# A change to a kernel

A Trainium2 kernel in raw Bass. Each change is traced through the code before it is run; then its result is given, and at the end why.

## The inputs

From the reference program:

~~~python
D_MODEL = 1024
BATCH = 1
SEQ = 256
DEPTH = 1
GRID_W = 64
CTX_LEN = 256
NORM_EPS = 1e-6
N_MOD = 6
NA_HEADS = 16
NA_HEAD_DIM = 64
NA_WIDTH = NA_HEADS * NA_HEAD_DIM
NA_KH = 8
NA_KW = 16
ROPE_BASE = 10000.0
SSD_WIDTH = 2 * D_MODEL
SSD_HEAD_DIM = 64
SSD_HEADS = SSD_WIDTH // SSD_HEAD_DIM
SSD_GROUPS = 4
SSD_STATE = 128
SSD_CONV = 5
SSD_CHUNK = 128
SSD_XBC = SSD_WIDTH + 2 * SSD_GROUPS * SSD_STATE
N_EXPERTS = 16
EXPERT_FF = 2048
EC_CAPACITY_FACTOR = 2
IN_COLS = 3 * NA_WIDTH + SSD_WIDTH + SSD_XBC + 2 * SSD_HEADS + 2 * D_MODEL
DEPTH_2 = 2
HEAD_DIM = 64
A_HEADS = 4
A_VDIM = 2 * HEAD_DIM
B_HEADS = 8
B_BRANCHES = ((128, 1), (512, 4), (2048, 16))
B_BLOCK = 128
C_HEADS = 16
C_Q_RANK = 384
C_KV_RANK = 256
C_NOPE = 64
C_ROPE = 32
C_VDIM = 64
C_SCALE = (C_NOPE + C_ROPE) ** -0.5
IDX_HEADS = 8
IDX_DIM = 64
IDX_ROPE = 32
TOPK_MAX = 256
Q_BLOCK = 128
D_FF = 4 * D_MODEL
PLE_DIM = 256
ROPE_THETA = 10000.0
EPS = 1e-6
N_EVEN = (DEPTH_2 + 1) // 2
F32 = jnp.float32
def setup_inputs(seed=0):
    out = dict(first_inputs(seed))
    for name, value in second_inputs(seed + 1).items():
        if name != "x":
            out[name + "_2"] = value
    return out
def setup_inputs(seed=0):
    import zlib
    import numpy as np
    out = dict(_drawn_inputs(seed))
    spreads = {}
    factors = {'norm_post_ffn': 3.268,
     'na_rpb': 7.136,
     'ssd_d_skip': 4.442,
     'g_cq_2': 2.743,
     'g_ckv_2': 5.435}
    for name, (base, spread) in spreads.items():
        noise = np.random.default_rng([zlib.crc32(name.encode()), seed]).standard_normal(out[name].shape)
        drawn = base * np.exp(spread * noise) if base else spread * noise
        out[name] = jnp.asarray(drawn.astype(out[name].dtype))
    for name, factor in factors.items():
        out[name] = (out[name] * factor).astype(out[name].dtype)
    return out
~~~

## The kernel

This version passes the check below. Parts that the changes do not touch are left out, as marked.

~~~python
from contextlib import ExitStack
import numpy as np
import concourse.bass as bass
from concourse import mybir
F32 = mybir.dt.float32
F32R = mybir.dt.float32r
ALU = mybir.AluOpType
ACT = mybir.ActivationFunctionType
AX = mybir.AxisListType
P = 128
L = 256
TT = L // P
D = 1024
KT = D // P
EPS = 1e-6
NEG = -1e30
HD = 64
# ... lines 18 to 21 left out
SSD_W, SSD_HEADS, SSD_G, SSD_N, CONV = 2048, 32, 4, 128, 5
GB = SSD_W // SSD_G // P
GH = SSD_HEADS // SSD_G
NE, FF, CAP = 16, 2048, 32
A_HEADS, B_HEADS = 4, 8
C_HEADS, CQ, CKV, CROPE, CNOPE = 16, 384, 256, 32, 64
# ... lines 28 to 31 left out
SKIP0 = 4 * SSD_HEADS + 4 * HD
BIASES = 5
ADA_FIRST, ADA_SET = 4, 4
LAM_INIT = 0.2
# ... lines 36 to 47 left out
def constants():
# ... lines 49 to 76 left out
    turned = np.concatenate([cr[0][:32], cr[1][:32]])
# ... lines 78 to 97 left out
def layouts(v):
# ... lines 99 to 110 left out
    pc = [col(a["b_ada"][0])] + [col(a["norm_" + n][0]) for n in ("pre_mix", "post_mix", "pre_ffn", "post_ffn")]
# ... lines 112 to 127 left out
    bias = np.where(ok[None], a["na_rpb"][0][:, dr, dc], f(NEG)).astype(f)
# ... lines 129 to 132 left out
    for n, c0, c1, kt, width in (("qk", 0, 2 * D, KT, 256), ("v", 2 * D, z0, 4, 512), ("z", z0, x0, KT, 256), ("x", x0, bc0, KT, 256),
                                 ("bc", bc0, dt0, KT, SSD_N), ("dt", dt0, dt0 + 2 * SSD_HEADS, KT, 2 * SSD_HEADS),
                                 ("g", dt0 + 2 * SSD_HEADS, w.shape[1], KT, 256)):
# ... lines 136 to 143 left out
    for n, kt, width in (("mlp_in", KT, 256), ("mlp_out", 4, 512), ("ple_proj", 2, D)):
# ... lines 145 to 163 left out
def build(nc, d, out):
    es = ExitStack()
    with es:
# ... lines 167 to 179 left out
        late = sb("late", [P, 4 * D])
# ... lines 181 to 188 left out
        heads = sb("heads", [P, SKIP0 + SSD_HEADS])
# ... lines 190 to 195 left out
        lam = sb("lam", [P, 8])
        sT = sb("sT", [P, KT, 32 + 2 * (ADA_SET - 1)])
        small = sb("small", [P, 64])
        epsc = sb("epsc", [P, 1])
        bank = [es.enter_context(nc.psum_tensor(f"bank{i}", [P, 512], F32)) for i in range(8)]
# ... lines 201 to 206 left out
        def pc(name, i, n=1):
            return pcol[:, PCOL[name] + i:PCOL[name] + i + n]
        ident, ones = cm("ident"), cm("ones")
# ... lines 210 to 229 left out
        gemm_ready, gemm_freed = sem("gemm_ready"), sem("gemm_freed")
# ... lines 231 to 240 left out
        raw_ready, swap_ready, swap_freed, rope_done = (sem(n) for n in (
            "raw_ready", "swap_ready", "swap_freed", "rope_done"))
        bias_in = [sem(f"bias_in{i}") for i in range(BIASES)]
        att_scores, att_biased, att_exp, att_probs, att_turned, att_copied, att_out, att_stored = (sem(n) for n in (
            "att_scores", "att_biased", "att_exp", "att_probs", "att_turned", "att_copied", "att_out", "att_stored"))
        counts = {}
        def stepper(eng, s):
            def link(ins):
                counts[id(s)] = counts.get(id(s), 0) + 1
                ins.then_inc(s, 1)
                eng.wait_ge(s, counts[id(s)])
# ... lines 252 to 262 left out
        GROUP, groups = {}, 0
# ... lines 264 to 272 left out
        SPLIT = []
# ... lines 274 to 325 left out
        FIRST_EXPERT, EXPERT_KEPT = len(chunks), 8
# ... lines 327 to 372 left out
        def split_upper(act, name):
            c = CHUNK[name]
            act.wait_ge(slot_full[c % SLOTS], slot_count(c))
            act.copy(halves_of(name, ring_parts)[1], halves_of(name, ring)[0]).then_inc(hi_made, 1)
        def split_lower(dve, name):
            lo, hi = halves_of(name, ring_parts)
            dve.wait_ge(hi_made, SPLIT.index(name) + 1)
            dve.tensor_tensor(lo, halves_of(name, ring)[0], hi, ALU.subtract).then_inc(lo_made, 1)
        PIECE = 512
        def split_lower_pool(pool, name):
# ... lines 383 to 386 left out
            for c in range(0, kt * n, PIECE):
                ins = pool.tensor_tensor(lo[:, c:c + PIECE], whole[:, c:c + PIECE], hi[:, c:c + PIECE], ALU.subtract)
            ins.then_inc(lo_made, 1)
# ... lines 390 to 398 left out
        def product3(pe, out, a, b, start, stop):
            pe.matmul(out, a[0], b[0], start=start, stop=False)
            pe.matmul(out, a[0], b[1], start=False, stop=False)
            return pe.matmul(out, a[1], b[0], start=False, stop=stop)
# ... lines 403 to 407 left out
        def feat_groups(pe, name, blocks, rows, t0, t1, first, n_groups, ready=None):
            for i in range(n_groups):
                n, block = first + i, blocks + i
                w = split_chunk(pe, name if name in CHUNK else f"{name}_{block // 2}")
                c = block % 2 * P
                if n >= 4:
                    pe.wait_ge(gemm_freed, n - 3)
                for k in range(KT):
                    if ready is not None and i == 0:
                        ready(pe, k)
# ... lines 418 to 423 stand in the diff
                for i in range(tiles):
                    n = first + i
# ... lines 426 to 432 stand in the diff
                if u == 0:
                    last.then_inc(chunk_used, 1)
        def feat_groups_whole(pe, name, blocks, act, t0, t1, first, n_groups):
            w = slot(name)
            wait_chunk(pe, name)
            kt = chunks[CHUNK[name]][1]
            for i in range(n_groups):
# ... lines 440 to 446 left out
        def token_groups_whole(pe, name, act, tiles, width, first):
# ... lines 448 to 450 left out
            for i in tiles:
# ... lines 452 to 454 left out
                for k in range(kt):
                    last = pe.matmul(bank[n % 4][:, 0:width], act[:, k, i * P:(i + 1) * P], w[:, k, 0:width],
                                     start=k == 0, stop=k == kt - 1)
                last.then_inc(gemm_ready, 1)
        def rows_product(pe, name, rows, before_last):
            for t in range(TT):
                for h in range(2):
# ... lines 462 to 466 left out
                    for k in range(KT):
                        last = pe.matmul(bank[4 + 2 * t + h][:, :], rows[:, k, t * P:(t + 1) * P], w[:, k, :], start=k == 0, stop=k == KT - 1)
                    last.then_inc(rows_ready, 1)
        def rows_product3(pe, name, rows, before_last, made):
# ... lines 471 to 489 left out
        hn_hi, hn_lo = (hn_parts[:, i, 0:KT, :] for i in range(2))
        def root_of_rows(act, halves, junk, c, done, squared=None, first=0):
# ... lines 492 to 502 left out
            act.activation(small[:, c + 3:c + 4], small[:, c + 1:c + 2], ACT.Sqrt, bias=small[:, c + 2:c + 3], scale=1.0 / D).then_inc(done, 1)
# ... lines 504 to 538 left out
        def turned_tile(dve, end, t, mul=None, parts=False, lower=None):
            link = stepper(dve, dve_step)
            lower = hn_lo if lower is None else lower
            for j in range(2):
# ... lines 543 to 545 left out
                if mul is None and parts:
                    hi, lo = (x[:, 4 * j:4 * j + 4, t * P:(t + 1) * P] for x in (hn_hi, gate_lo))
                    link(dve.tensor_copy(hi, src))
                    dve.tensor_tensor(lo, src, hi, ALU.subtract).then_inc(hn_made, 1)
# ... lines 550 to 558 left out
                for k in range(4):
                    i = 4 * j + k
                    ins = dve.scalar_tensor_tensor(lower[:, i, t * P:(t + 1) * P], src[:, k, :], mul[:, i:i + 1],
                                                   hn_hi[:, i, t * P:(t + 1) * P], ALU.mult, ALU.subtract)
                ins.then_inc(hn_made, 1)
# ... lines 564 to 584 left out
        def residual(dve, end, tmp, t):
# ... lines 586 to 590 left out
            for h in range(2):
                x = x_halves[t][h]
                dve.scalar_tensor_tensor(x, tmp[:, 2 * t + h, :], small[:, c:c + 1], x, ALU.mult, ALU.add).then_inc(x_done, 1)
# ... lines 594 to 632 left out
        def first_root(act, i):
            act.wait_ge(sq_done, 2 * i + 2)
            act.activation(small[:, 8 + 2 * i:10 + 2 * i], small[:, 2 * i:2 * i + 2], ACT.Sqrt, bias=epsc[:, :], scale=1.0 / D).then_inc(std_done, 1)
# ... lines 636 to 647 left out
        def upper_rows(act, i, k):
            act.activation(hT_hi[:, k, i * L:(i + 1) * L], (xT, cT)[i][:, k, :], ACT.Identity,
                           bias=(mod, modc)[i][:, k:k + 1], scale=mul1[:, i, k:k + 1]).then_inc(upper_made, 1)
# ... lines 651 to 658 left out
        def ada_act(act):
# ... lines 660 to 664 left out
            for t in range(TT):
                act.activation(xn_x[:, t, :], x_early[:, t, :], ACT.Square, accum_out=small[:, t:t + 1]).then_inc(sq_done, 1)
# ... lines 667 to 669 left out
            act.copy(hi[:, 0:1024], whole[:, 0:1024]).then_inc(first_halves, 1)
            act.copy(hi[:, 1024:2048], whole[:, 1024:2048]).then_inc(hi_made, 1)
# ... lines 672 to 677 left out
        def ctx_square(act, t):
            act.wait_ge(ctx_in, 16)
            act.activation(xn_c[:, t, :], ctx[:, t, :], ACT.Square, accum_out=small[:, 2 + t:3 + t]).then_inc(sq_done, 1)
        def take_ctx(act, g):
            act.wait_ge(tr_ready, 4 + g + 1)
            act.copy(cT[:, 2 * g:2 * g + 2, :], bank[6 + g % 2][:, :].rearrange("p (k l) -> p k l", k=2)).then_inc(ctx_taken, 1)
# ... lines 684 to 688 left out
        def ada_pool(pool):
# ... lines 690 to 692 left out
            for c in range(1024, 2048, PIECE):
                ins = pool.tensor_tensor(lo[:, c:c + PIECE], whole[:, c:c + PIECE], hi[:, c:c + PIECE], ALU.subtract)
            ins.then_inc(first_halves, 1)
# ... lines 696 to 729 left out
        def ada_dve(dve):
            link = stepper(dve, dve_step)
            dve.memset(epsc[:, :], EPS).then_inc(eps_pads_ready, 1)
# ... lines 733 to 745 left out
            dve.tensor_tensor(lo[:, 0:1024], halves_of("q0_0", ring)[0][:, 0:1024], hi[:, 0:1024], ALU.subtract).then_inc(lo_made, 1)
# ... lines 747 to 750 left out
            dve.scalar_tensor_tensor(mul1[:, 0, :], mod[:, 8:16], 1.0, pc("pre_mix", 0, 8), ALU.add, ALU.mult).then_inc(mul1_ready, 1)
# ... lines 752 to 759 left out
            dve.scalar_tensor_tensor(mul1[:, 1, :], modc[:, 8:16], 1.0, pc("pre_mix", 0, 8), ALU.add, ALU.mult).then_inc(mul1_ready, 1)
# ... lines 761 to 791 left out
        def grow_out(copy, eng, i):
            for h in range(2):
                eng.wait_ge(grow_ready, 2 * i + h + 1)
                copy(grow[:, 512 * h:512 * h + 512], bank[4 + h][:, :]).then_inc(grow_in, 1)
        rope_n = {"act": 0, "pe": 0, "dve": 0}
# ... lines 797 to 806 left out
        def rope_act(act, group, extra=None):
# ... lines 808 to 810 left out
            if n >= 2:
                act.wait_ge(rope_done, n - 1)
# ... lines 813 to 816 left out
            act.copy(raw[:, n % 2, :], gemm_bank(group)[:, 0:L]).then_inc(gemm_freed, 1)
# ... lines 818 to 824 left out
        def roped_groups(pe, name, rows, t1, swap, between, ready=None, extra={}):
            n = GROUP[name]
            for b in range(4):
                feat_groups(pe, name, b, rows, 0, t1, n + b, 1, ready if b == 0 else None)
# ... lines 829 to 832 left out
            between()
            rope_pe(pe, n + 3, swap)
        def rope_dve(dve, cos, sin, outs):
            link = stepper(dve, dve_step)
            n = rope_n["dve"]
            rope_n["dve"] += 1
            dve.wait_ge(swap_ready, n + 1)
            if n:
                dve.wait_ge(rope_done, n)
# ... lines 842 to 844 left out
            for i, (dst, p0, p1) in enumerate(outs):
                ins = dve.tensor_tensor(dst, rp[p0:p1, 0, :], rp[p0:p1, 1, :], ALU.add)
                if i < len(outs) - 1:
                    link(ins)
            ins.then_inc(rope_done, 1)
        AHEAD, TURN = 3, 4
        SCORES = (0, 1, 2, 7)
        SOFT = 4
        stat = sb("stat", [P, 3, SOFT])
        LEAST, TOTAL, SHARE = range(3)
        counted = {"sets": 0, "units": 0, "values": 0}
        class Attention:
            def __init__(self, units, parts, width, bias, scale, s, pr, turned, turned_banks, score_banks=SCORES):
                self.score_banks = score_banks
                self.units, self.parts, self.width, self.bias = units, parts, width, bias
                self.scale, self.s, self.pr, self.turned, self.turned_banks = scale, s, pr, turned, turned_banks
                self.sets, self.first = counted["sets"], counted["units"]
                counted["sets"] += units * parts
                counted["units"] += units
            def turned_bank(self, u):
                return bank[self.turned_banks[u % len(self.turned_banks)]]
            def score_bank(self, i):
# ... lines 867 to 897 stand in the diff
                A.before_bias(dve, i)
                u, w = i // A.parts, A.width(i // A.parts)
# ... lines 900 to 911 stand in the diff
                elif i % 2 == 0:
# ... lines 913 to 956 stand in the diff
            blk, qt, side = unit(u)
            return 2 * blk + side
        def head_values(A, v, PT, heads, causal, first, store, banks=(4, 5)):
            def value(pe, u):
                blk, qt, side = unit(u)
                if qt == 0 or side == 0:
                    return
                pe.wait_ge(att_copied, A.first + u + 1)
                if blk >= len(banks):
                    pe.wait_ge(att_stored, first // 2 + blk - len(banks) + 1)
                n = A.width(u) // P
                for k in range(n):
                    q0 = P if causal and k == 1 else 0
                    for s in range(2):
                        h = 2 * blk + s
                        last = pe.matmul(bank[banks[blk % len(banks)]][64 * s:64 * s + 64, q0:L], v[:, k, HD * h:HD * h + HD], PT[:, h % 3, k, q0:L],
                                         start=k == 0, stop=k == n - 1)
                last.then_inc(att_out, 1)
            def after(dve, u):
                blk, qt, side = unit(u)
                if qt == 0 or side == 0:
                    return
                dve.wait_ge(att_out, first // 2 + blk + 1)
                dve.tensor_copy(store(blk), bank[banks[blk % len(banks)]][:, 0:L]).then_inc(att_stored, 1)
            def turned_free(act, u):
                h = head_of(u)
                if h >= 3:
                    act.wait_ge(att_out, first // 2 + (h - 3) // 2 + 1)
            counted["values"] += heads
            return value, after, turned_free
# ... lines 987 to 993 left out
        s_na, pr_na, PT_na = r2.take(AHEAD, 512), r2.take(AHEAD, 512), r2.take(3, 4, L)
# ... lines 995 to 1017 left out
        def first_queries(pe):
            x = [t[:, :, 0:L] for t in hT]
            def add(w, b, k, i, first=False, last=False):
                return pe.matmul(bank[b][:, 0:L], w[:, k, b % 2 * P:b % 2 * P + P], x[i][:, k, :], start=first, stop=last,
                                 skip_group_check=True)
            def parts(name):
# ... lines 1024 to 1087 left out
        def first_half_pe(pe):
# ... lines 1089 to 1096 left out
            pe.wait_ge(rope_done, 8)
            pe.wait_ge(gemm_freed, GROUP["v0"] + 4)
        def first_half_act(act):
# ... lines 1100 to 1118 left out
            act.copy(ada_more[:, 0, :], bank[7][:, :]).then_inc(ada_copied, 1)
# ... lines 1120 to 1122 left out
        def take_values(act, hf):
            for i in range(4):
                g = GROUP[f"v{hf}"] + i
                act.wait_ge(gemm_ready, g + 1)
                act.copy(v_na[:, i, :], bank[g % 4][:, :]).then_inc(gemm_freed, 1)
# ... lines 1128 to 1260 left out
        def na_scores_of(hf):
            def scores(pe, u, b):
                blk, qt, side = unit(u)
                p = slice(64 * side, 64 * side + 64)
                return pe.matmul(b[:, :], q_halves[hf][p, blk, qt * P:(qt + 1) * P], kT_halves[hf][p, blk, :], start=True, stop=True)
# ... lines 1266 to 1295 left out
        av = free[:, 0:256].rearrange("p (t h) -> p t h", t=4)
# ... lines 1297 to 1429 left out
        def ssd_pool(pool):
            units = [n for n in SPLIT[SPLIT.index("xs1_0"):SPLIT.index("gates_7") + 1] if not n.startswith("z")]
# ... lines 1432 to 1467 left out
        def ssd_pe(pe):
# ... lines 1469 to 1479 left out
            def scores(g):
                pe.wait_ge(conv_silu, XB * g + XB)
                pe.wait_ge(xt_done, 5 * g + 4)
                for s in range(TT):
                    last = pe.matmul(bank[7][:, s * L:(s + 1) * L], conv[:, 4, 0, s * P:(s + 1) * P], convC, start=True, stop=True)
                last.then_inc(cb_ready, 1)
# ... lines 1486 to 1705 left out
        def ssd_dve(dve):
# ... lines 1707 to 1740 left out
            def weight(g, i):
# ... lines 1742 to 1750 left out
                for dr in range(2):
# ... lines 1752 to 1756 left out
                    else:
                        ins = dve.tensor_tensor(per_head(xw[:, dr, i - 2, :]), src, spread(wctx[:, i - 2, h]), ALU.mult)
                        ins.then_inc(xw_done, 1)
                if i >= 2:
                    dve.wait_ge(xw_done, 4 * g + 2 * (i - 1))
                    ins = dve.drain()
# ... lines 1763 to 1775 left out
            def add_carried(g):
                for dr in range(2):
                    for t in range(TT):
# ... lines 1779 to 1781 left out
                        ins = dve.tensor_tensor(yoff[:, t, :], yoff[:, t, :], yo2, ALU.add)
# ... lines 1783 to 1974 left out
        def route_exp(act, t):
            act.wait_ge(aff_max, t + 1)
            act.activation(aff[:, t, :], bank[t][:, 0:NE], ACT.Exp, bias=small[:, 26 + t:27 + t],
                           accum_out=small[:, 28 + t:29 + t]).then_inc(aff_exp, 1)
# ... lines 1979 to 2010 left out
        HALF = NE // 2
# ... lines 2012 to 2097 left out
        FE = FIRST_EXPERT
# ... lines 2099 to 2132 left out
        def expert_pe(pe, e, e2):
            first = type(e) is int and e == 0
            rows = xgT[:, HALF] if first else xg[:, e2]
# ... lines 2136 to 2283 left out
        def take_ple(act, l, i):
            t, h = i // 2, i % 2
            act.wait_ge(pp_ready, 4 * l + i + 1)
            act.copy(ppl[:, t, 512 * h:512 * h + 512], ple_bank(i)[:, :]).then_inc(pp_taken, 1)
# ... lines 2288 to 2328 left out
        def mlp_act(act, l):
            units = units_of(l)
            split_upper(act, units[SPLIT_EARLY])
            def round_hid(m):
                act.wait_ge(hid_squared, 2 * UPS * l + m + 1)
                act.copy(hid_hi[:, m, :], hid_s[:, m % HID_BUFS, :]).then_inc(hid_rounded, 1)
            for i in range(UPS):
                for m in (2 * i, 2 * i + 1):
# ... lines 2337 to 2340 left out
                    act.copy(hid_s[:, m % HID_BUFS, :], bank[n % 4][:, L:2 * L]).then_inc(hid_crossed, 1)
# ... lines 2342 to 2355 left out
        def mlp_dve(dve, l):
            units = units_of(l)
            dve.wait_ge(lo_made, SPLIT.index(units[SPLIT_EARLY]))
            split_lower(dve, units[SPLIT_EARLY])
            def lower_hid(m):
                dve.wait_ge(hid_rounded, 2 * UPS * l + m + 1)
                dve.tensor_tensor(hid_lo[:, m, :], hid_s[:, m % HID_BUFS, :], hid_hi[:, m, :], ALU.subtract).then_inc(hid_made, 1)
            for i in range(UPS):
                for m in (2 * i, 2 * i + 1):
# ... lines 2365 to 2367 left out
                    dve.tensor_tensor(s, s, bank[n % 4][:, 0:L], ALU.add).then_inc(gemm_freed, 1)
# ... lines 2369 to 2440 left out
        def ple_dve(dve, l):
            link = stepper(dve, dve_step)
            for t in range(TT):
                for h in range(2):
# ... lines 2445 to 2449 left out
                    dve.tensor_tensor(x, x, gterm[:, h, :], ALU.add).then_inc(x_done, 1)
# ... lines 2451 to 2463 left out
        v_ab = {t: r6.take(TT, 512) for t in "ab"}
        s_ab, pr_ab = r6.take(SOFT, L), r6.take(AHEAD, L)
        PT_a, PT_b = r6.take(2, TT, P), r6.take(3, TT, L)
        first_map = r6.take(L)
        oA, oA2 = r6.take(8, P), r6.take(8, P)
        obT = r6.take(KT, L)
        sub = r6.take(4, 8)
        lam_sub_sum, lam_sub_root, av_ready, av_stored, sub_done, sub_ready, sub_out = (sem(n) for n in (
            "lam_sub_sum", "lam_sub_root", "av_ready", "av_stored", "sub_done", "sub_ready", "sub_out"))
        causal_w = lambda qt: P * (qt + 1)
        def mask_of(m, qt):
            return masks[:, m, 0:P] if qt == 0 else masks[:, m, P:3 * P]
# ... lines 2476 to 2511 stand in the diff
                    if b % 2:
                        ab_split(split_lower, dve, f"{t}q_{b // 2}")
                for b in range(4):
                    rope_dve(dve, tb("ab_kc"), tb("ab_ks"), [(k_ab[t][:, b, :], 0, 128)])
                    if b % 2:
# ... lines 2517 to 2529 stand in the diff
                h, qt = u // 2, u % 2
                p = slice(64 * m, 64 * m + 64)
                return pe.matmul(b[:, 0:causal_w(qt)], q_ab["a"][p, h, qt * P:(qt + 1) * P], k_ab["a"][p, h, 0:causal_w(qt)],
                                 start=True, stop=True)
            def value_a(pe, u):
                h, qt = u // 2, u % 2
                pe.wait_ge(att_copied, AA.first + u + 1)
                if u >= 2:
                    pe.wait_ge(av_stored, u - 1)
                for k in range(qt + 1):
# ... lines 2540 to 2564 stand in the diff
            ple_products(pe, 0, ATTENTION)
        AB.values_first = counted["values"] - 8
        def ab_att_act(act):
# ... lines 2568 to 2577 stand in the diff
            link = stepper(dve, dve_step)
            dve.wait_ge(tab_in, 32)
# ... lines 2580 to 2599 stand in the diff
        tmp_o = ro.take(4, 512)
        r9 = Region(AFTER_N)
        cct = r9.take(TT, CW)
        krep = r9.take(TT, P)
        kirep = r9.take(TT, P)
        rot = r9.take(2, TT, 64)
        kiT = r9.take(L)
        assert r9.at >= AFTER_N + KT * L
# ... lines 2608 to 2620 left out
        s_c, pr_c, PT_c = r9.take(SOFT, L), r9.take(AHEAD, L), r9.take(3, TT, L)
# ... lines 2622 to 2626 left out
        AC = Attention(2 * C_HEADS, 1, lambda u: causal_w(unit(u)[1]), lambda u: bsel[:, unit(u)[1], 0:causal_w(unit(u)[1])], C_SCALE, lambda i: s_c[:, i % SOFT, :], pr_c,
                       lambda u: PT_c[:, head_of(u) % 3, 0:unit(u)[1] + 1, unit(u)[1] * P:unit(u)[1] * P + P], (3, 6), (1, 2, 7, 0))
        AC.together = 1
        AC.values_first = counted["values"]
        AC.hooks = head_values(AC, v_c, PT_c, C_HEADS, True, counted["values"], lambda blk: oTc[:, blk, :])
# ... lines 2632 to 2639 left out
        def c_pe(pe):
            rows = hn_hi, cin_lo
# ... lines 2642 to 2719 left out
            def scores(pe, u, b):
                h, qt = head_of(u), unit(u)[1]
                if qt == 0:
                    pe.wait_ge(q_rotated, h + 1)
                if u < 4:
                    pe.wait_ge(gemm_freed, GROUP["uq"] + C_HEADS - (3, 2, 2, 0)[u])
                return pe.matmul(b[:, 0:causal_w(qt)], q_c[:, h, qt * P:(qt + 1) * P], k_c[:, h, 0:causal_w(qt)], start=True, stop=True)
# ... lines 2727 to 2730 left out
        def c_act(act):
            link = stepper(act, act_step)
            junk = acc.rearrange("p t l -> p (t l)")
            def latent_root(t, j):
# ... lines 2735 to 2737 left out
                act.activation(stc[:, 4 + 2 * j + t:5 + 2 * j + t], stc[:, 2 * j + t:2 * j + t + 1], ACT.Sqrt, bias=epsc[:, :],
                               scale=1.0 / n).then_inc(c_std, 1)
            def round_latent(i):
                act.wait_ge(ct_ready, i + 1)
                gain = pc("cq", i) if i < 3 else pc("ckv", i - 3)
                act.activation(latT_hi[:, i, :], latent_bank(i)[:, 0:L], ACT.Copy, scale=gain).then_inc(lat_rounded, 1)
            for i, (c, t) in enumerate(((1, 0), (0, 0), (0, 1), (1, 1))):
# ... lines 2745 to 2747 left out
                act.copy(cct[:, t, 512 * c:512 * c + w], bank[n % 4][:, 0:w]).then_inc(gemm_freed, 1)
# ... lines 2749 to 2763 left out
            for n in range(2 * IDX_HEADS):
# ... lines 2765 to 2771 left out
                if n % 2:
# ... lines 2773 to 2776 left out
                    act.copy(k_c[64:128, 2 * b + 1, :], bank[g % 4][64:128, 0:L]).then_inc(gemm_freed, 1)
            split_upper(act, "uq_1")
            for i in range(4):
# ... lines 2780 to 2782 left out
                act.copy(v_c[:, t, 512 * h:512 * h + 512], bank[n % 4][:, :]).then_inc(gemm_freed, 1)
            split_upper(act, "uq_2")
            for h in range(C_HEADS):
# ... lines 2786 to 2789 left out
                act.copy(q_c[:, h, :], bank[n % 4][:, 0:L]).then_inc(gemm_freed, 1)
# ... lines 2791 to 2801 left out
        def c_dve(dve):
            link = stepper(dve, dve_step)
            def turned_block(i):
                b = latent_bank(i)
                dve.wait_ge(ct_ready, i + 1)
                if i < 5:
                    gain = pc("cq", i) if i < 3 else pc("ckv", i - 3)
                    dve.wait_ge(lat_rounded, ROUNDED_ROWS + i + 1)
                    ins = dve.scalar_tensor_tensor(latT_lo[:, i, :], b[:, 0:L], gain, latT_hi[:, i, :], ALU.mult, ALU.subtract)
                elif i == 6:
                    for odd in range(2):
                        p = slice(64 - 64 * odd, 128 - 64 * odd)
                        ins = dve.tensor_copy(k_c[p, odd:C_HEADS:2, :], b[p, 0:L].unsqueeze(1).broadcast_to([64, C_HEADS // 2, L]))
                        if not odd:
                            link(ins)
                else:
                    ins = dve.tensor_copy(kiT, b[:, 0:L])
# ... lines 2819 to 2888 left out
        def _(sp):
# ... lines 2890 to 2945 left out
            after = FE + EXPERT_KEPT * NE
# ... lines 2947 to 3065 left out
~~~

## The check

Each version is built for the chip and then run in the instruction-level simulator with its race detector on. The run must end, and the outputs must be finite and agree with the reference within bounds. A version can fail by a data race, a semaphore race, a deadlock, NaN or inf, wrong values, a read of memory that it has not written, or a refusal by the build. The simulator fills memory that was never written with NaN and refuses most reads of bytes that still belong to an earlier tile. The race detector takes semaphore waits and drains, with what follows from them, as order. Queue order serves between TensorE's matmuls and transposes, except in the row-tile case below; on another engine it does not order a compute instruction's write after an earlier compute instruction's read, whatever the distance. It also counts as data races, when nothing orders them, two engines on one PSUM bank and 32-partition quadrant, reads included; two matmuls from different row tiles of one tiling mode into one bank and quadrant; and two Pool instructions in which different Q7 cores both read or both write the same 16 partitions, the cores being counted from each operand's start partition. A wait on an engine's compute instruction covers its earlier compute instructions. Most reads of SBUF or PSUM bytes last written under another tensor's name are refused, padding included.

## Change 1, to the kernel above

~~~diff
--- before.py
+++ after.py
@@ -418,6 +418,9 @@
                     last = product3(pe, bank[n % 4][:, 0:t1 - t0], [x[:, k, c:c + P] for x in w], [x[:, k, t0:t1] for x in rows],
                                     k == 0, k == KT - 1)
                 last.then_inc(gemm_ready, 1)
+        def value_bank(n):
+            i = n - GROUP["bv"]
+            return bank[(3, 6)[i]] if i in (0, 1) else bank[n % 4]
         def token_groups(pe, name, rows, tiles, first):
             for u in range(2):
                 w = split_chunk(pe, f"{name}_{u}")
@@ -426,7 +429,7 @@
                     if u == 0 and n >= 4:
                         pe.wait_ge(gemm_freed, n - 3)
                     for k in range(4):
-                        last = product3(pe, bank[n % 4][:, :], [x[:, 4 * u + k, i * P:(i + 1) * P] for x in rows], [x[:, k, :] for x in w],
+                        last = product3(pe, value_bank(n)[:, :], [x[:, 4 * u + k, i * P:(i + 1) * P] for x in rows], [x[:, k, :] for x in w],
                                         u == 0 and k == 0, u == 1 and k == 3)
                     if u == 1:
                         last.then_inc(gemm_ready, 1)
@@ -867,31 +870,49 @@
                 return bank[self.score_banks[i % len(self.score_banks)]]
             before_bias = staticmethod(lambda dve, i: None)
             together = 2
+            follows = None
+            def pr_slot(self, u):
+                return (u + (self.follows.units if self.follows else 0)) % AHEAD
+            def pe_steps(self):
+                return self.units * self.parts + TURN + 2
+            def act_steps(self):
+                return self.units * self.parts + TURN
+            def dve_steps(self):
+                return self.units * self.parts + TURN + 5
+        def att_pe_step(pe, A, scores, value, between, step):
+            n = A.units * A.parts
+            if step in between:
+                between[step](pe)
+            if step < n and step % A.together == 0:
+                biased = step + A.together - len(A.score_banks)
+                if biased > 0 or A.follows:
+                    pe.wait_ge(att_biased, A.sets + biased)
+                for i in range(A.together):
+                    scores(pe, step + i, A.score_bank(step + i)).then_inc(att_scores, 1)
+            i = step - TURN - 2
+            if 0 <= i < n and i % A.parts == A.parts - 1:
+                value(pe, i // A.parts)
+            i = step - TURN
+            if 0 <= i < n and i % A.parts == A.parts - 1:
+                u = i // A.parts
+                pe.wait_ge(att_probs, A.first + u + 1)
+                back = len(A.turned_banks)
+                if u >= back or A.follows:
+                    pe.wait_ge(att_copied, A.first + u - back + 1)
+                for k in range(A.width(u) // P):
+                    last = pe.transpose(A.turned_bank(u)[:, k * P:(k + 1) * P], A.pr[:, A.pr_slot(u), k * P:(k + 1) * P], ident)
+                last.then_inc(att_turned, 1)
         def att_pe(pe, A, scores, value, between={}):
-            n = A.units * A.parts
-            for step in range(n + TURN + 2):
-                if step in between:
-                    between[step](pe)
-                if step < n and step % A.together == 0:
-                    biased = step + A.together - len(A.score_banks)
-                    if biased > 0:
-                        pe.wait_ge(att_biased, A.sets + biased)
-                    for i in range(A.together):
-                        scores(pe, step + i, A.score_bank(step + i)).then_inc(att_scores, 1)
-                i = step - TURN - 2
-                if 0 <= i < n and i % A.parts == A.parts - 1:
-                    value(pe, i // A.parts)
-                i = step - TURN
-                if 0 <= i < n and i % A.parts == A.parts - 1:
-                    u = i // A.parts
-                    pe.wait_ge(att_probs, A.first + u + 1)
-                    back = len(A.turned_banks)
-                    if u >= back:
-                        pe.wait_ge(att_copied, A.first + u - back + 1)
-                    for k in range(A.width(u) // P):
-                        last = pe.transpose(A.turned_bank(u)[:, k * P:(k + 1) * P], A.pr[:, u % AHEAD, k * P:(k + 1) * P], ident)
-                    last.then_inc(att_turned, 1)
-        def att_dve(dve, A, after, lam_of=None, between={}):
+            for step in range(A.pe_steps()):
+                att_pe_step(pe, A, scores, value, between, step)
+        def two_pe(pe, first, second):
+            late = first[0].units * first[0].parts
+            for step in range(late + second[0].pe_steps()):
+                if step >= late:
+                    att_pe_step(pe, *second, step - late)
+                if step < first[0].pe_steps():
+                    att_pe_step(pe, *first, step)
+        def att_dve_step(dve, A, after, lam_of, between, step):
             link = stepper(dve, dve_step)
             n = A.units * A.parts
             def bias(i):
@@ -900,12 +921,14 @@
                 dve.wait_ge(att_scores, A.sets + i + 1)
                 if i >= SOFT:
                     dve.wait_ge(att_probs, A.first + (i - SOFT) // A.parts + 1)
+                elif A.follows:
+                    dve.wait_ge(att_probs, A.first + (i - SOFT) // A.follows.parts + 1)
                 dve.tensor_tensor_reduce(out=A.s(i)[:, 0:w], in0=A.score_bank(i)[:, 0:w], in1=A.bias(u), scale=-A.scale, scalar=3e38,
                                          op0=ALU.add, op1=ALU.min, accum_out=stat[:, LEAST, i % SOFT:i % SOFT + 1]).then_inc(att_biased, 1)
             def probs(i):
                 u, w = i // A.parts, A.width(i // A.parts)
-                e, pr, share = A.s(i)[:, 0:w], A.pr[:, u % AHEAD, 0:w], stat[:, SHARE, i % SOFT:i % SOFT + 1]
-                if i % A.parts == A.parts - 1 and u >= AHEAD:
+                e, pr, share = A.s(i)[:, 0:w], A.pr[:, A.pr_slot(u), 0:w], stat[:, SHARE, i % SOFT:i % SOFT + 1]
+                if i % A.parts == A.parts - 1 and (u >= AHEAD or A.follows):
                     dve.wait_ge(att_turned, A.first + u - AHEAD + 1)
                 if A.parts == 1:
                     dve.tensor_scalar(pr, e, share, None, ALU.mult).then_inc(att_probs, 1)
@@ -913,44 +936,62 @@
                     link(dve.tensor_scalar(lam_of[1][:, 0:w], e, share, None, ALU.mult))
                 else:
                     dve.scalar_tensor_tensor(pr, e, share, lam_of[1][:, 0:w], ALU.mult, ALU.add).then_inc(att_probs, 1)
-            for step in range(0, n + TURN + 5, 2):
-                for i in (step, step + 1):
-                    if i in between:
-                        between[i](dve)
-                    if i < n:
-                        bias(i)
-                i = step - 2
-                if 0 <= i < n:
-                    pair = slice(i % SOFT, i % SOFT + 2)
-                    dve.wait_ge(att_exp, A.sets + i + 2)
-                    link(dve.reciprocal(stat[:, SHARE, pair], stat[:, TOTAL, pair]))
-                    if A.parts == 2:
-                        second = stat[:, SHARE, i % SOFT + 1:i % SOFT + 2]
-                        link(dve.tensor_tensor(second, second, lam_of[0], ALU.mult))
-                    probs(i)
-                    probs(i + 1)
-                for i in (step - TURN - 4, step - TURN - 3):
-                    if 0 <= i < n and i % A.parts == A.parts - 1:
-                        after(dve, i // A.parts)
+            for i in (step, step + 1):
+                if i in between:
+                    between[i](dve)
+                if i < n:
+                    bias(i)
+            i = step - 2
+            if 0 <= i < n:
+                pair = slice(i % SOFT, i % SOFT + 2)
+                dve.wait_ge(att_exp, A.sets + i + 2)
+                link(dve.reciprocal(stat[:, SHARE, pair], stat[:, TOTAL, pair]))
+                if A.parts == 2:
+                    second = stat[:, SHARE, i % SOFT + 1:i % SOFT + 2]
+                    link(dve.tensor_tensor(second, second, lam_of[0], ALU.mult))
+                probs(i)
+                probs(i + 1)
+            for i in (step - TURN - 4, step - TURN - 3):
+                if 0 <= i < n and i % A.parts == A.parts - 1:
+                    after(dve, i // A.parts)
+        def att_dve(dve, A, after, lam_of=None, between={}):
+            for step in range(0, A.dve_steps(), 2):
+                att_dve_step(dve, A, after, lam_of, between, step)
+        def two_dve(dve, first, second):
+            late = first[0].units * first[0].parts
+            for step in range(0, late + second[0].dve_steps(), 2):
+                if step >= late:
+                    att_dve_step(dve, *second, step - late)
+                if step < first[0].dve_steps():
+                    att_dve_step(dve, *first, step)
+        def att_act_step(act, A, turned_free, between, step):
+            n = A.units * A.parts
+            if step in between:
+                between[step](act)
+            i = step
+            if i < n:
+                u, w = i // A.parts, A.width(i // A.parts)
+                j = i % SOFT
+                act.wait_ge(att_biased, A.sets + i + 1)
+                s = A.s(i)[:, 0:w]
+                act.activation(s, s, ACT.Exp, bias=stat[:, LEAST, j:j + 1], scale=-1.0, accum_out=stat[:, TOTAL, j:j + 1]).then_inc(att_exp, 1)
+            i = step - TURN
+            if 0 <= i < n and i % A.parts == A.parts - 1:
+                u = i // A.parts
+                act.wait_ge(att_turned, A.first + u + 1)
+                turned_free(act, u)
+                k = A.width(u) // P
+                act.copy(A.turned(u), A.turned_bank(u)[:, 0:k * P].rearrange("p (k q) -> p k q", q=P)).then_inc(att_copied, 1)
         def att_act(act, A, turned_free, between={}):
-            n = A.units * A.parts
-            for step in range(n + TURN):
-                if step in between:
-                    between[step](act)
-                i = step
-                if i < n:
-                    u, w = i // A.parts, A.width(i // A.parts)
-                    j = i % SOFT
-                    act.wait_ge(att_biased, A.sets + i + 1)
-                    s = A.s(i)[:, 0:w]
-                    act.activation(s, s, ACT.Exp, bias=stat[:, LEAST, j:j + 1], scale=-1.0, accum_out=stat[:, TOTAL, j:j + 1]).then_inc(att_exp, 1)
-                i = step - TURN
-                if 0 <= i < n and i % A.parts == A.parts - 1:
-                    u = i // A.parts
-                    act.wait_ge(att_turned, A.first + u + 1)
-                    turned_free(act, u)
-                    k = A.width(u) // P
-                    act.copy(A.turned(u), A.turned_bank(u)[:, 0:k * P].rearrange("p (k q) -> p k q", q=P)).then_inc(att_copied, 1)
+            for step in range(A.act_steps()):
+                att_act_step(act, A, turned_free, between, step)
+        def two_act(act, first, second):
+            late = first[0].units * first[0].parts
+            for step in range(late + second[0].act_steps()):
+                if step >= late:
+                    att_act_step(act, *second, step - late)
+                if step < first[0].act_steps():
+                    att_act_step(act, *first, step)
         def unit(u):
             return u // 4, u // 2 % 2, u % 2
         def head_of(u):
@@ -2476,36 +2517,48 @@
         AA = Attention(8, 2, lambda u: causal_w(u % 2), lambda u: mask_of(0, u % 2), 1.0, lambda i: s_ab[:, i % SOFT, :], pr_ab, lambda u: PT_a[:, u % 2, 0:u % 2 + 1, :], (3, 6))
         AB = Attention(16, 1, lambda u: causal_w(unit(u)[1]), lambda u: mask_of(1, unit(u)[1]), 1.0, lambda i: s_ab[:, i % SOFT, :], pr_ab,
                        lambda u: PT_b[:, head_of(u) % 3, 0:unit(u)[1] + 1, unit(u)[1] * P:unit(u)[1] * P + P], (3, 6))
+        AB.follows = AA
         AB.hooks = head_values(AB, v_ab["b"], PT_b, 8, True, counted["values"], lambda blk: obT[:, 4 + blk, :])
         def ab_proj_pe(pe):
             for t in "ab":
                 for m in "qk":
                     roped_groups(pe, t + m, (hn_hi, hn_lo), L, "swap32", lambda: None, halves_turned(EXPERTS) if t + m == "aq" else None)
-                token_groups(pe, t + "v", (hn_hi, hn_lo), TT, GROUP[t + "v"])
+                if t == "a":
+                    token_groups(pe, "av", (hn_hi, hn_lo), TT, GROUP["av"])
+        def take_rows(act, t):
+            for i in range(TT):
+                n = GROUP[t + "v"] + i
+                act.wait_ge(gemm_ready, n + 1)
+                act.copy(v_ab[t][:, i, :], value_bank(n)[:, :]).then_inc(gemm_freed, 1)
         def ab_split(split, eng, name):
             if CHUNK[name] + 3 <= CHUNK["bv_1"]:
                 split_after(split, eng, name)
         def ab_proj_act(act):
             split_upper(act, "ak_0")
+            act.wait_ge(lam_sub_sum, 2)
+            act.activation(lam[:, 2:4], lam[:, 0:2], ACT.Exp).then_inc(lam_sub_root, 1)
             for t in "ab":
                 for m in "qk":
                     for b in range(4):
                         rope_act(act, GROUP[t + m] + b)
                         if b % 2:
                             ab_split(split_upper, act, f"{t}{m}_{b // 2}")
-                for i in range(TT):
-                    n = GROUP[t + "v"] + i
-                    act.wait_ge(gemm_ready, n + 1)
-                    act.copy(v_ab[t][:, i, :], bank[n % 4][:, :]).then_inc(gemm_freed, 1)
+                if t == "a":
+                    take_rows(act, t)
                 for u in range(2):
                     ab_split(split_upper, act, f"{t}v_{u}")
-            act.wait_ge(lam_sub_sum, 2)
-            act.activation(lam[:, 2:4], lam[:, 0:2], ACT.Exp).then_inc(lam_sub_root, 1)
         def ab_proj_dve(dve):
             link = stepper(dve, dve_step)
+            hv = heads[:, 128:SKIP0].rearrange("p (i d) -> p i d", i=4)
+            for i in range(2):
+                dve.tensor_tensor_reduce(out=oA[:, i, 0:HD], in0=hv[:, 2 * i, :], in1=hv[:, 2 * i + 1, :], scale=1.0, scalar=0.0,
+                                         op0=ALU.mult, op1=ALU.add, accum_out=lam[:, i:i + 1]).then_inc(lam_sub_sum, 1)
             dve.wait_ge(lo_made, SPLIT.index("ak_0"))
             split_lower(dve, "ak_0")
             dve.wait_ge(tab_in, 32)
+            dve.wait_ge(lam_sub_root, 1)
+            link(dve.tensor_tensor(lam[:, 4:5], lam[:, 2:3], lam[:, 3:4], ALU.subtract))
+            link(dve.tensor_scalar(lam[:, 5:6], lam[:, 4:5], -1.0, -LAM_INIT, ALU.mult, ALU.add))
             for t in "ab":
                 for b in range(4):
                     rope_dve(dve, tb("ab_qc"), tb("ab_qs"), [(q_ab[t][:, b, :], 0, 128)])
@@ -2517,13 +2570,6 @@
                         ab_split(split_lower, dve, f"{t}k_{b // 2}")
                 for u in range(2):
                     ab_split(split_lower, dve, f"{t}v_{u}")
-            hv = heads[:, 128:SKIP0].rearrange("p (i d) -> p i d", i=4)
-            for i in range(2):
-                dve.tensor_tensor_reduce(out=oA[:, i, 0:HD], in0=hv[:, 2 * i, :], in1=hv[:, 2 * i + 1, :], scale=1.0, scalar=0.0,
-                                         op0=ALU.mult, op1=ALU.add, accum_out=lam[:, i:i + 1]).then_inc(lam_sub_sum, 1)
-            dve.wait_ge(lam_sub_root, 1)
-            link(dve.tensor_tensor(lam[:, 4:5], lam[:, 2:3], lam[:, 3:4], ALU.subtract))
-            link(dve.tensor_scalar(lam[:, 5:6], lam[:, 4:5], -1.0, -LAM_INIT, ALU.mult, ALU.add))
         def ab_att_pe(pe):
             def scores_a(pe, i, b):
                 u, m = i // 2, i % 2
@@ -2540,25 +2586,29 @@
                     last = pe.matmul(bank[4 + u % 2][:, 0:P], PT_a[:, u % 2, k, :], v_ab["a"][:, k, h * P:(h + 1) * P],
                                      start=k == 0, stop=k == qt)
                 last.then_inc(av_ready, 1)
-            pe.wait_ge(gemm_freed, GROUP["bv"] + TT)
-            pe.wait_ge(rope_done, rope_n["dve"])
-            att_pe(pe, AA, scores_a, value_a)
-            def turn_a(pe, r):
+            pe.wait_ge(gemm_freed, GROUP["bv"])
+            pe.wait_ge(rope_done, rope_n["pe"] - 8)
+            def values_of_b(pe):
+                token_groups(pe, "bv", (hn_hi, hn_lo), TT, GROUP["bv"])
+                pe.wait_ge(gemm_freed, GROUP["bv"] + TT)
+            def turn_a(pe):
+                pe.wait_ge(att_biased, AB.sets + 16)
                 pe.wait_ge(sub_done, 1)
-                if r:
-                    pe.wait_ge(sub_out, 2)
-                for i in range(4):
-                    last = pe.transpose(bank[5][:, i * P:(i + 1) * P], oA[:, 4 * r + i, :], ident)
-                last.then_inc(sub_ready, 1)
-            def sub_taken(pe):
-                pe.wait_ge(sub_out, 4)
-            pe.wait_ge(av_stored, 8)
+                for i in range(8):
+                    last = pe.transpose(bank[i // 4][:, i % 4 * P:(i % 4 + 1) * P], oA[:, i, :], ident)
+                    if i % 4 == 3:
+                        last.then_inc(sub_ready, 1)
             def scores_b(pe, u, b):
                 blk, qt, side = unit(u)
                 p = slice(64 * side, 64 * side + 64)
+                if u == 0:
+                    pe.wait_ge(rope_done, rope_n["pe"])
                 return pe.matmul(b[:, 0:causal_w(qt)], q_ab["b"][p, blk, qt * P:(qt + 1) * P], k_ab["b"][p, blk, 0:causal_w(qt)],
                                  start=True, stop=True)
-            att_pe(pe, AB, scores_b, AB.hooks[0], {6: lambda pe: turn_a(pe, 0), 9: lambda pe: turn_a(pe, 1), 13: sub_taken})
+            def value_b(pe, u):
+                pe.wait_ge(av_stored, 8)
+                AB.hooks[0](pe, u)
+            two_pe(pe, (AA, scores_a, value_a, {4: values_of_b}), (AB, scores_b, value_b, {20: turn_a}))
             pe.wait_ge(sub_out, 4)
             pe.wait_ge(att_stored, (AB.values_first + 8) // 2)
             rows_product(pe, "o0", obT, lambda pe: turn_tile(pe, ATTENTION, 0))
@@ -2568,10 +2618,10 @@
             def free_a(act, u):
                 if u >= 2:
                     act.wait_ge(av_ready, u - 1)
-            att_act(act, AA, free_a)
-            act.wait_ge(lam_sub_sum, 3)
-            act.activation(sub[:, 1, :], sub[:, 0, :], ACT.Sqrt, bias=epsc[:, :], scale=1.0 / P).then_inc(lam_sub_root, 1)
-            att_act(act, AB, AB.hooks[2])
+            def root_a(act):
+                act.wait_ge(lam_sub_sum, 3)
+                act.activation(sub[:, 1, :], sub[:, 0, :], ACT.Sqrt, bias=epsc[:, :], scale=1.0 / P).then_inc(lam_sub_root, 1)
+            two_act(act, (AA, free_a, {4: lambda act: take_rows(act, "b")}), (AB, AB.hooks[2], {16: root_a}))
             split_upper(act, units_of(0)[0])
             close_attention_act(act, 0, ATTENTION, rows_ready, [ROWS["o0"] + j + 1 for j in range(4)], tmp_o)
         def ab_att_dve(dve):
@@ -2580,20 +2630,22 @@
             def after_a(dve, u):
                 dve.wait_ge(av_ready, u + 1)
                 dve.tensor_copy(oA[:, u, :], bank[4 + u % 2][:, 0:P]).then_inc(av_stored, 1)
-            att_dve(dve, AA, after_a, lam_of=(lam[:, 5:6], first_map))
-            dve.wait_ge(av_stored, 8)
-            link(dve.tensor_tensor(oA2, oA, oA, ALU.mult))
-            dve.tensor_reduce(sub[:, 0, :], oA2, AX.X, ALU.add).then_inc(lam_sub_sum, 1)
+                dve.wait_ge(av_stored, u + 1)
+                ins = dve.tensor_tensor_reduce(out=oA2[:, u, :], in0=oA[:, u, :], in1=oA[:, u, :], scale=1.0, scalar=0.0,
+                                               op0=ALU.mult, op1=ALU.add, accum_out=sub[:, 0, u:u + 1])
+                if u == 7:
+                    ins.then_inc(lam_sub_sum, 1)
             def scale_a(dve):
                 dve.wait_ge(lam_sub_root, 2)
                 link(dve.reciprocal(sub[:, 2, :], sub[:, 1, :]))
                 link(dve.tensor_scalar(sub[:, 3, :], sub[:, 2, :], 1.0 - LAM_INIT, None, ALU.mult))
                 dve.tensor_tensor(oA, oA, sub[:, 3, :].unsqueeze(2).broadcast_to([P, 8, P]), ALU.mult).then_inc(sub_done, 1)
-            def take_a(dve, r):
-                dve.wait_ge(sub_ready, r + 1)
-                for i in range(2):
-                    dve.tensor_scalar(obT[:, 2 * r + i, :], bank[5][:, i * L:i * L + L], pc("sub", 0), None, ALU.mult).then_inc(sub_out, 1)
-            att_dve(dve, AB, AB.hooks[1], between={3: scale_a, 8: lambda dve: take_a(dve, 0), 11: lambda dve: take_a(dve, 1)})
+            def take_a(dve):
+                for r in range(2):
+                    dve.wait_ge(sub_ready, r + 1)
+                    for i in range(2):
+                        dve.tensor_scalar(obT[:, 2 * r + i, :], bank[r][:, i * L:i * L + L], pc("sub", 0), None, ALU.mult).then_inc(sub_out, 1)
+            two_dve(dve, (AA, after_a, (lam[:, 5:6], first_map), {}), (AB, AB.hooks[1], None, {18: scale_a, 22: take_a}))
             dve.wait_ge(grow_loaded, 16)
             close_dve(dve, ATTENTION, tmp_o, pc("mlp_pre2", 0, 8), parts=True)
         ro = Region(r6.at)
~~~

### Trace

1. The diff, hunk by hunk.
 - `value_bank`: the two "bv" groups go to banks 3 and 6; other groups keep `n % 4`. `token_groups` uses it.
 - Attention: `follows`, `pr_slot`, and step counts. The PE, DVE and ACT bodies become step functions; `two_pe`, `two_dve` and `two_act` run AB's step `step - 16` before AA's step `step`. Touched: `att_scores`, `att_biased`, `att_exp`, `att_probs`, `att_turned`, `att_copied`, the slots of `s`, `pr` and `stat`.
 - `AB.follows = AA`.
 - Projection: the "bv" product and its copies move into attention at step 4. The lambda work (`lam`, `oA` as scratch, `lam_sub_sum`, `lam_sub_root`) moves to the start.
 - `ab_att_pe`: a weaker entry wait on `gemm_freed`; `turn_a` uses banks 0 and 1 at AB step 20; `value_b` waits on `av_stored`.
 - `ab_att_act`: `root_a` at AB step 16, `take_rows` for b at AA step 4.
 - `ab_att_dve`: squares summed per unit into `sub`; `scale_a` at 18, `take_a` at 22.

2. Constants: AA has 8 units with 2 parts, so 16 sets; AB has 16 units with 1 part. `late` = 16, TURN = 4, AHEAD = 3, SOFT = 4. `AB.first = AA.first + 8` and `AB.sets = AA.sets + 16`. Below, AA.first and AA.sets count as 0.

3. Soft slots at the seam. AB bias 0 uses s slot 0, last used by AA set 12 (unit 6). Its wait is `A.first + (i - SOFT) // A.follows.parts + 1` = 8 - 2 + 1 = 7, so units 0 to 6 are done. Bias 2 waits for 8, and unit 7's probs are issued at DVE step 16, before step 18. The slots close.

4. Score banks. AB step 0 writes banks 0 and 1, last holding AA sets 12 and 13; the wait is `att_biased` >= 16 - 2 = 14. AB step 2 waits for 16. These close. Turned banks: AB unit 0 uses bank 3, last used by AA unit 6, and the wait is `att_copied` >= 8 + 0 - 2 + 1 = 7. This closes.

5. The bv product. PE step 4 calls `values_of_b` before scores 4 and 5. Could ACT be stuck before `take_rows`? ACT steps 0 to 3 need `att_biased` up to 4, and scores 0 to 3 were issued at PE steps 0 and 2 without a bias wait. ACT reaches step 4 and copies banks 3 and 6, and the PE passes `gemm_freed` at `GROUP["bv"] + TT`. The first transpose into bank 3 is at PE step 5. No cycle there.

6. The entry wait `rope_done, rope_n["pe"] - 8` lets scores 2 and 3 (banks 2 and 7) and bv (banks 3 and 6) start while DVE may still read the swap bank of the last b ropes. The swap banks are in lines left out, so this stays open. `scores_b` waits for the full `rope_done` at u = 0.

7. Lambda at the start. DVE issues both sums, then waits for `lo_made` and splits "ak_0", whose upper part ACT makes first. ACT then waits `lam_sub_sum` >= 2, already issued, and raises `lam_sub_root` to 1. No cycle. The earlier users of `oA`'s bytes are in left-out lines.

8. `after_a`: the copy to `oA[:, u, :]` raises `av_stored`; the DVE waits for u + 1, then squares. Only u = 7 raises `lam_sub_sum` to 3, and that wait covers the earlier sums on the queue. `scale_a` overwrites `oA` after `lam_sub_root` >= 2, which follows from `lam_sub_sum` >= 3, so the earlier reads are ordered.

9. Where does `after_a(7)` stand in the DVE stream? In `att_dve_step`, `for i in (step - TURN - 4, step - TURN - 3)` must hit i = 15, so step - 7 = 15 and AA step is 22. At step 20 the pair is 12 and 13, giving u = 6. So after DVE step 20 `av_stored` is 7, and the eighth increment comes in step 22. In `two_dve`, step 22 first runs `att_dve_step(dve, *second, step - late)`, which is AB step 6, and only then AA step 22.

10. DVE AB step 6 in full. Bias 6 and 7 wait for `att_scores` 16 + 8, which PE AB step 6 gives at its start. Then i = 4: `att_exp` >= 16 + 6 comes from ACT AB step 5, whose copy of unit 1 needs only the transpose of PE AB step 5. Then `probs(4)` waits `att_turned` >= 8 + 4 - 3 + 1 = 10, AB units 0 and 1, transposed at PE AB steps 4 and 5. Then `probs(5)` waits `att_turned` >= 8 + 5 - 3 + 1 = 11, which needs AB unit 2.

11. Where is AB unit 2 transposed? `i = step - TURN` = 2 at PE AB step 6, global step 22. In `att_pe_step` the value block stands before the transpose block. At AB step 6, `i = step - TURN - 2` = 0 and `value(pe, 0)` is called. That is `value_b`, whose first line is unconditional: `pe.wait_ge(av_stored, 8)`, before `head_values` can return early for u = 0.

12. Can that wait be met otherwise? `av_stored` rises only in `after_a`, once per AA unit, eight in all; the eighth stands behind `probs(5)` in DVE program order (step 9). The PE holds at `av_stored` >= 8 with the transpose of AB unit 2 behind it. The DVE holds at `att_turned` >= 11 with `after_a(7)` behind it. The cycle is:
 - PE wait `av_stored` >= 8 needs DVE `after_a(7)`;
 - `after_a(7)` is behind `probs(5)`'s wait for `att_turned` >= 11;
 - the eleventh `att_turned` is the PE transpose behind the first wait.
 Engine streams run in order, and each wait is put on its own engine's stream, so timing cannot break it.

13. Check of the counts for an off-by-one. AA unit 7 is transposed at PE step 15 + 4 = 19, so `att_turned` = 8 there; AB units 0 and 1 at steps 20 and 21 make 10. Eleven is not reached before step 22's transpose. AA's value for unit 7 is issued at PE step 21, so `av_ready` 8 is available, but DVE is not yet at `after_a(7)`. The counts hold.

14. The remaining hooks, had the run gone on. `turn_a` at PE step 20 waits for `att_biased` AB.sets + 16 and for `sub_done`, from DVE step 18. `take_a` at DVE step 22 waits for `sub_ready` from PE step 20. `root_a` at ACT step 16 precedes `scale_a`. Bank `i // 4` and the slices of `obT` match, and `sub_out` reaches 4. No further fault.

15. Weighing. The swap-bank overlap and early `oA` scratch depend on unseen lines and are only possible. The PE and DVE cycle at global step 22 follows from printed lines and occurs on every schedule. The forecast is a deadlock between the PE wait on `av_stored` and the DVE wait on `att_turned`.

Verdict before the run: it deadlocks (chance of passing: 2 in 100).

### Result

The version deadlocked.

~~~text
DeadlockException: Deadlock detected!
simulate(): machine quiescent with 26 timeline(s) still parked — deadlock:
  core 0 I-10431: parked on SemWait { wait: SyncWait { sync_type: semaphore, id: 151, ant_name: Some("att_turned"), wait_mode: sem_ge_imm, wait_value: Some(43), wait_reg: None }, receive_overhead_ns: 8 }
  core 0 I-13401: parked on SemWait { wait: SyncWait { sync_type: semaphore, id: 151, ant_name: Some("att_turned"), wait_mode: sem_ge_imm, wait_value: Some(43), wait_reg: None }, receive_overhead_ns: 7 }
  core 0 I-14941: parked on SemWait { wait: SyncWait { sync_type: semaphore, id: 157, ant_name: Some("hi_made"), wait_mode: sem_ge_imm, wait_value: Some(74), wait_reg: None }, receive_overhead_ns: 35 }
[cut]
~~~

## Trying a fix

Steps 10 to 12 hold. With AA.first likely 32, att_turned 43 is step 12's eleventh: probs(5) and ACT's copy of AB unit 2 both need it. hi_made 74 is likely downstream. The repair delays av_stored 8 until unit 3, the first whose value multiplies.

~~~diff
--- before.py
+++ after.py
@@ -2607,5 +2607,6 @@
                                  start=True, stop=True)
             def value_b(pe, u):
-                pe.wait_ge(av_stored, 8)
+                if u == 3:
+                    pe.wait_ge(av_stored, 8)
                 AB.hooks[0](pe, u)
             two_pe(pe, (AA, scores_a, value_a, {4: values_of_b}), (AB, scores_b, value_b, {20: turn_a}))
~~~

PE AB step 6 now reaches its transpose, so DVE passes probs(5) and runs after_a(7). Unit 3's value comes at PE AB step 9, still waits for all eight stores, and is the first AB write to bank 4; later values follow it. The printed counts for root_a, scale_a, turn_a and take_a close. The remaining risk is a race or an overlap in left-out lines, such as the swap banks or the split chunks, hidden by the deadlock. Chance of passing: 77 in 100.

The patched version passed the check.

The pass confirms that the unconditional wait closed the cycle, and finds no second fault; the patched version was not run on a chip. The patch cures the fault and gives up no part of the change. At unit 3 bank 4 needs only seven stores; the eighth guards bank 5, first used at unit 7. The 32 rests on left-out lines, as does the reading of `hi_made`.

## Why change 1 failed

The rule comes from the code: each engine meets its own waits in order, so a wait placed ahead of an increment must not need it. Before the change, `att_pe`, `att_act` and `att_dve` ran all of AA before AB, so `pe.wait_ge(av_stored, 8)` stood ahead of no transpose that AA's stores needed. A chip would hang too (not run): the Trainium skill's "Debugging Trainium Hangs" names unsatisfiable semaphore waits as a cause.

The trace in hindsight. The forecast was right, with the right cause. Steps 9 to 12 decided it, and step 13's recount holds. Step 6's doubt about the swap banks and step 7's about the earlier bytes of `oA` rested on left-out lines; the patched version keeps both and passes, which settles them for the checker only. Step 14's finding that the later hooks hold is borne out by the same pass.

To carry over. When two pipelines are interleaved on several engines, write each engine's program order at the seam and check that every new cross-pipeline wait stands, in its own engine's order, after every instruction of that engine on which the awaited increment depends, directly or through another engine. A wait in a call that does no work guards nothing there, and it does harm where it stands ahead of such an instruction.
